# A change to a kernel

A Trainium2 kernel in raw Bass. Each change is traced through the code before it is run; then its result is given, and at the end why.

## The inputs

From the reference program:

~~~python
D_MODEL = 1024
BATCH = 1
SEQ = 256
DEPTH = 2
GRID_W = 64
CTX_LEN = 256
HEAD_DIM = 64
MIX_WIDTH = D_MODEL
RET_WIDTH = MIX_WIDTH // 4
SSD_WIDTH = MIX_WIDTH // 2
NA_WIDTH = MIX_WIDTH - RET_WIDTH - SSD_WIDTH
RET_HEADS = RET_WIDTH // HEAD_DIM
RET_DK = HEAD_DIM
SSD_HEADS = SSD_WIDTH // HEAD_DIM
SSD_HEADDIM = HEAD_DIM
SSD_GROUPS = 2
SSD_STATE = 64
SSD_CONV = 3
NA_HEADS = NA_WIDTH // HEAD_DIM
NA_WIN_ROWS = 8
NA_WIN_COLS = 16
NA_QBLOCK_COLS = 16
NA_KEY_COLS = NA_QBLOCK_COLS + NA_WIN_COLS
SCAN_CHUNK = 128
N_EXPERTS = 16
N_GROUPS = 4
EXPERTS_PER_GROUP = N_EXPERTS // N_GROUPS
TOP_K = 2
D_EXPERT = D_MODEL // 2
ROPE_BASE = 10000.0
EPS = 1e-6
IN_COLS = 4 * RET_WIDTH + 2 * SSD_WIDTH + 2 * SSD_GROUPS * SSD_STATE + 2 * SSD_HEADS + 3 * NA_WIDTH
SSD_XBC = SSD_WIDTH + 2 * SSD_GROUPS * SSD_STATE
SSD_XB = SSD_WIDTH + SSD_GROUPS * SSD_STATE
kernel_name = "hybrid_prefix_retention_ssd_natten_moe"
~~~

The reference program's inputs, by name, type and shape:

~~~text
x: float32 [1, 256, 1024]
c: float32 [1, 1024]
ctx: float32 [1, 256, 1024]
c_ctx: float32 [1024]
w_mod: float32 [2, 1024, 6144]
b_mod: float32 [2, 6144]
norm_mix: float32 [2, 1024]
norm_ffn: float32 [2, 1024]
w_in: float32 [2, 1024, 3088]
w_out: float32 [2, 1024, 1024]
ret_decay_f: float32 [2, 4]
ret_decay_b: float32 [2, 4]
ssd_conv_w: float32 [2, 3, 768]
ssd_conv_b: float32 [2, 768]
ssd_dt_bias_f: float32 [2, 8]
ssd_dt_bias_b: float32 [2, 8]
ssd_a_log_f: float32 [2, 8]
ssd_a_log_b: float32 [2, 8]
ssd_d: float32 [2, 8]
ssd_norm: float32 [2, 512]
na_q_norm: float32 [2, 64]
na_k_norm: float32 [2, 64]
na_rpb: float32 [2, 4, 15, 31]
router_w: float32 [1024, 16]
router_b: float32 [16]
w_gate: float32 [2, 16, 1024, 512]
w_up: float32 [2, 16, 1024, 512]
w_down: float32 [2, 16, 512, 1024]
~~~

## The kernel

This version passes the check below. Parts that the changes do not touch are left out, as marked.

~~~python
from contextlib import ExitStack
import math
import numpy as np
import concourse.bass as bass
from concourse import mybir
F32 = mybir.dt.float32
U32 = mybir.dt.uint32
I32 = mybir.dt.int32
ALU = mybir.AluOpType
ACT = mybir.ActivationFunctionType
AX = mybir.AxisListType
P = 128
D = 1024
KD = D // P
DEPTH = 2
GRID = 64
CTX = 256
SEQ = 256
TOK = CTX + SEQ
NT = TOK // P
HD = 64
RET_H, SSD_H, NA_H = 4, 8, 4
NH = SSD_H + RET_H
STATE = 64
NE = 16
# ... lines 26 to 29 left out
IN_PIECES = (("bc_dt", 2048, 272), ("x", 1536, 512), ("ret_qk", 0, 512), ("ret_vg", 512, 512),
             ("z", 1024, 512), ("na_qk", 2320, 512), ("na_v", 2832, 256))
CAP = P
# ... lines 33 to 39 stand in the diff
C_COS = C_MASK + 64
C_SIN = C_COS + 128
# ... lines 42 to 46 left out
L_BMOD, L_NMIX, L_NFFN, L_CW, L_CB = 0, 48, 56, 64, 82
N_COLP = 88
R_DTB, R_DEC, R_D, R_NQK, R_NORM = 0, 16, 40, 48, 560
N_ROWP = 1072
def shape_constants():
# ... lines 52 to 64 left out
    first = np.clip(q - 8, 0, GRID - 16)
    c[:, C_MASK:C_MASK + GRID] = np.where((k >= first) & (k < first + 16), 0.0, NEG)
    inv = (1.0 / (10000.0 ** (np.arange(16, dtype=np.float32) / 16))).astype(np.float32)
    for n in range(2):
        t = np.arange(P) + n * P
        for axis, pos in enumerate((t // GRID, t % GRID)):
            ang = pos[:, None].astype(np.float32) * inv
            for half in range(2):
                at = n * 64 + axis * 32 + half * 16
# ... lines 74 to 81 left out
def trunk(nc, ins, out):
    x, ctx_in = ins["x"], ins["ctx"]
    es = ExitStack()
    with es:
        sems = {}
        def S(name):
            if name not in sems:
                sems[name] = es.enter_context(nc.semaphore(name))
            return sems[name]
        def per_layer(name, l):
            T = len(tiles(l))
# ... lines 93 to 106 stand in the diff
            table.update(dict.fromkeys(("mf_dve", "mb_pool", "diag_pe"), 2 * T))
# ... lines 108 to 114 stand in the diff
        def upto(name, l, n):
            return n + sum(per_layer(name, m) for m in range(l))
        def sb(name, *shape):
            return es.enter_context(nc.sbuf_tensor(name, [P, *shape], F32))
        h = sb("h", NT, D)
        featT = sb("featT", KD, TOK)
# ... lines 121 to 131 stand in the diff
        stat2 = sb("stat2", 64)
        pw = sb("pw", 64)
# ... lines 134 to 140 stand in the diff
            n = int(np.prod(shape))
            at = cursor[0]
            cursor[0] += n
            assert cursor[0] <= ARENA
# ... lines 145 to 153 left out
        XV = carve(NT, NH * HD)
        at = cursor[0]
# ... lines 156 to 160 left out
        BCT = carve(2, TOK)
        Bt = carve(NT, P)
        retT = carve(4, TOK)
        naT = carve(4, TOK)
        at = cursor[0]
# ... lines 166 to 169 left out
        at = cursor[0]
        Hs = carve(2, NT, 384)
# ... lines 172 to 174 left out
        y2 = carve(NH, HD)
# ... lines 176 to 180 left out
        Mret = carve(RET_H, P)
# ... lines 182 to 186 left out
        at = cursor[0]
        cursor[0] = at_gate
        diag = carve(2, D)
# ... lines 190 to 192 left out
        at = cursor[0]
        dx = carve(SSD_H, HD)
        cursor[0] = at
        PT = carve(2, 4, P)
        bias = carve(NA_H, 6, GRID)
# ... lines 198 to 203 left out
        EX = carve(288)
# ... lines 205 to 212 left out
        slots = [ring[:, 0, :], ring[:, 1, :]] + [carve(SLOT) for _ in range(4)]
# ... lines 214 to 230 left out
        place = carve(NT, NE)
# ... lines 232 to 241 left out
        gathered = [Xg[:, 0, :], diag[:, 0, :]]
        back = gathered + [Yb[:, 0, :], Yb[:, 1, :]]
        ps = es.enter_context(nc.psum_tensor("ps", [P, 8, 512], F32))
        ident = const[:, C_ID:C_ID + P]
# ... lines 246 to 251 stand in the diff
            return ap.rearrange("p (g c) -> p g c", g=2)[:, :, 0:4 * n]
# ... lines 253 to 261 left out
        def spread(ap, n):
            return ap.unsqueeze(2).to_broadcast([P, ap.shape[1], n])
        def repeat(ap, n):
            return ap.unsqueeze(1).to_broadcast([P, n, ap.shape[1]])
        def tiles(l):
            return list(range(NT)) if l < DEPTH - 1 else [2, 3]
        def in_jobs(l):
            jobs = [("bc_dt", "f", 4, "A"), ("bc_dt", "f", 5, "A"), ("bc_dt", "dt", 0, "D")]
            jobs += [("x", "f", f, "A") for f in range(4)]
            jobs += [("ret_qk", "t", t, "D") for t in range(NT)]
            jobs += [("ret_vg", "t", t, "A") for t in range(NT)]
            jobs += [("z", "t", t, "A") for t in tiles(l)]
            jobs += [("na_qk", "t", t, "D") for t in range(NT)]
            jobs += [("na_v", "t", t, "D") for t in range(NT)]
            return jobs
# ... lines 277 to 283 left out
        STATE_STEPS = ((0, 0), (1, 1), (0, 1), (1, 0), (0, 2), (1, 3))
# ... lines 285 to 287 left out
        def att_units(l):
            return [(t, hd) for t in tiles(l) for hd in range(NA_H)]
        def segs(l):
            return [0, 1] if l < DEPTH - 1 else [1]
        def dve_jobs_done(l, name, i):
# ... lines 293 to 309 stand in the diff
            return r * NE + (i * 2 + c)
        def load_rounds(eng, l):
            eng.wait_ge(S("rounds_dve"), upto("rounds_dve", l, 1))
            first = 0
            for m in range(l):
                first = first + eng.value_load(rounds[0:1, m:m + 1], min_val=1, max_val=len(tiles(m)))
            return first, eng.value_load(rounds[0:1, l:l + 1], min_val=1, max_val=len(tiles(l)))
        rows_in = [nc.dram_tensor(f"ffn_rows{l}", (P * len(tiles(l)), D), F32, kind="Internal").ap() for l in range(DEPTH)]
        rows_out = [nc.dram_tensor(f"expert_rows{l}", (NO_ROW + 1, D), F32, kind="Internal").ap() for l in range(DEPTH)]
        block = es.enter_context(nc.Block())
        @block.sync
        def _(sp):
            sp.dma_start(const[:, :], ins["consts"]).then_inc(S("ld_const"), 16)
            sp.dma_start(condT[:, :, :], ins["condT"]).then_inc(S("ld_cond"), 16)
            sp.dma_start(h[:, 0:2, :], ctx_in.rearrange("(t p) d -> p t d", p=P)).then_inc(S("ld_h0"), 16)
            sp.dma_start(h[:, 2:4, :], x.rearrange("(t p) d -> p t d", p=P)).then_inc(S("ld_h1"), 16)
# ... lines 326 to 346 stand in the diff
                for half, dr0 in ((0, 5), (1, 4)):
                    for hd in range(NA_H):
                        base = ((l * NA_H + hd) * 15 + dr0) * 31 + 15 - (GRID - 1)
                        sp.dma_start(bias[64 * half:64 * half + 64, hd, :, :],
# ... lines 351 to 365 stand in the diff
                    k = 8 if j < 2 else 4
# ... lines 367 to 374 stand in the diff
                for c, j in ((0, 2), (1, 0), (1, 1), (1, 2)):
                    load_expert(c, c, j)
                sp.wait_ge(S("turn_act"), upto("turn_act", l, KD))
                sp.dma_start(rows_in[l].rearrange("(t p) d -> p t d", p=P), tokA[:, tiles(l)[0]:NT, :]
                             ).then_inc(S("f_stored"), 16)
                sp.wait_ge(S("zero_pool"), 1)
                sp.dma_start(rows_out[l][NO_ROW:NO_ROW + 1, :].rearrange("o (p c) -> (o p) c", p=P), zero8[:, :]
                             ).then_inc(X("no_row", l), 16)
                first, R = load_rounds(sp, l)
# ... lines 384 to 390 left out
            sp.wait_ge(S("h_end"), upto("h_end", DEPTH - 1, 2))
            for l in range(DEPTH):
                sp.wait_ge(X("no_row", l), 16)
            sp.dma_start(out.rearrange("(t p) d -> p t d", p=P), h[:, 2:4, :]).then_inc(S("stored"), 16)
            sp.wait_ge(S("stored"), 16)
        @block.tensor
        def _(pe):
# ... lines 398 to 417 stand in the diff
                    pe.wait_ge(S("mod_evac"), upto("mod_evac", l, 1))
                for k in range(KD):
                    if k >= 4:
                        pe.wait_ge(S(which + "_evac"), upto(which + "_evac", l, k - 3))
                    for j, t in enumerate(ts):
                        i = tr(ps[:, 1 + k % 4, P * t:P * t + P], tokA[:, t, P * k:P * k + P], ident)
                    i.then_inc(S(which + "_tr"), 1)
            def project(l):
                jobs = in_jobs(l)
                pe.wait_ge(S("a_evac"), upto("a_evac", l, KD))
# ... lines 428 to 436 stand in the diff
                        if d:
                            pe.wait_ge(S("in_dve"), upto("in_dve", l, d))
                    bank = ps[:, n % 4, :]
                    if kind == "f":
# ... lines 441 to 456 left out
            def turn_operands(l):
                jobs = in_jobs(l)
# ... lines 459 to 492 left out
            def states(l):
                pe.wait_ge(S("x_evac"), upto("x_evac", l, 5))
                pe.wait_ge(S("ret_evac"), upto("ret_evac", l, NT))
                for n, (d, t) in enumerate(STATE_STEPS):
# ... lines 497 to 499 left out
                    bank = ps[:, 3 + n % 2, :]
                    for g in range(2):
                        mm(bank[64 * g:64 * g + 64, 0:256], Bt[:, t, 64 * g:64 * g + 64],
                           VW[:, 6 * g:6 * g + 4, :], start=True, stop=True)
                    for r in range(RET_H):
                        i = mm(bank[64 * (r % 2):64 * (r % 2) + 64, 256 + 64 * (r // 2):320 + 64 * (r // 2)],
# ... lines 506 to 511 stand in the diff
                if n > 0:
# ... lines 513 to 515 left out
                for hf in range(2):
# ... lines 517 to 522 stand in the diff
                    s = slice(64 * g, 64 * g + 64)
                    mm(ps[:, 6 + g, 0:P], BCT[s, 0, c], BCT[s, 1, c], start=True, stop=True)
                for r in range(RET_H):
                    s = slice(64 * (r % 2), 64 * (r % 2) + 64)
                    o = P * (1 + r // 2)
                    i = mm(ps[:, 6 + r % 2, o:o + P], retT[s, 2 + r // 2, c], retT[s, r // 2, c],
                           start=True, stop=True)
                i.then_inc(S("sc_pe"), 1)
# ... lines 531 to 561 stand in the diff
                mm(ps[:, 6, :], GT, rf[:, 0:4, :], start=True, stop=False)
                mm(ps[:, 6, :], LT, rbk[:, 0:4, :], start=False, stop=True).then_inc(S("seg_pe"), 1)
                states(l)
                for n, t in enumerate(tiles(l)):
                    scan_tile(l, n, t)
            def attention(l):
                un = att_units(l)
                pe.wait_ge(S("comb_dve"), upto("comb_dve", l, len(tiles(l))))
                def scores(n):
                    t, hd = un[n]
# ... lines 572 to 583 left out
                def turn(n):
                    t, hd = un[n]
# ... lines 586 to 592 left out
                def values(n):
                    t, hd = un[n]
                    nk = NT if t >= 2 else 2
                    pe.wait_ge(S("pt_dve"), upto("pt_dve", l, n + 1))
                    tile = n // NA_H
# ... lines 598 to 604 stand in the diff
                scores(0)
                for n in range(N):
                    if n + 1 < N:
# ... lines 608 to 615 stand in the diff
                for k in range(KD):
                    if k >= 2:
                        pe.wait_ge(S("mixT"), upto("mixT", l, k - 1))
                    for t in ts:
                        i = tr(ps[:, 6 + k % 2, P * t:P * t + P], tokA[:, t, P * k:P * k + P], ident)
# ... lines 621 to 630 stand in the diff
                        for k in range(KD):
                            i = mm(ps[:, 4 + n % 2, :], featT[:, k, P * t:P * t + P], piece(p)[:, k, :],
                                   start=k == 0, stop=k == KD - 1)
                        i.then_inc(S("out_pe"), 1)
                        n += 1
            def gate_rows(l, which):
                pe.wait_ge(S(f"diag{which}"), upto(f"diag{which}", l, len(segs(l))))
# ... lines 638 to 661 left out
            def places(l):
                ts = tiles(l)
                pe.wait_ge(S("chosen_dve"), upto("chosen_dve", l, 1))
                of = lambda t: chosen[:, 4 * (t - ts[0]):4 * (t - ts[0]) + 4, :]
                for t in ts:
                    for u in range(ts[0], t + 1):
                        mm(ps[:, 1, NE * t:NE * t + NE], ONE if u < t else LT, of(u), start=u == ts[0], stop=u == t)
                for t in ts:
                    i = mm(ps[:, 2, 0:NE], ONE, of(t), start=t == ts[0], stop=t == ts[-1])
                i.then_inc(S("pos_pe"), 1)
            def experts(l):
# ... lines 673 to 707 left out
                def down(r, i, c):
# ... lines 709 to 712 left out
                    W = slots[3 * c + 2].rearrange("p (k c) -> p k c", k=4)
# ... lines 714 to 728 left out
                with pe.Fori(0, R) as n_round:
# ... lines 730 to 734 left out
                    pair(r, 0, False)
# ... lines 736 to 743 stand in the diff
                decay_sums(l)
# ... lines 745 to 754 left out
        def _(act):
            A = nc.scalar.activation
            chain = [0]
            def link(ins):
                chain[0] += 1
                ins.then_inc(S("act_chain"), 1)
# ... lines 761 to 766 stand in the diff
            def norm_evac(l, which, ts):
                m = 0 if which == "a" else 1
                act.wait_ge(S("modA"), upto("modA", l, 1))
                for k in range(0, KD):
                    act.wait_ge(S(which + "_tr"), upto(which + "_tr", l, k + 1))
# ... lines 772 to 778 stand in the diff
                nconv = 0
                act.wait_ge(S("pad_zero"), upto("pad_zero", l, 1))
                for n, (name, kind, i, eng) in enumerate(jobs):
                    if eng != "A":
                        continue
                    act.wait_ge(S("in_pe"), upto("in_pe", l, n + 1))
                    bank = ps[:, n % 4, :]
# ... lines 786 to 798 left out
                for n, f in enumerate((4, 5, 0, 1, 2, 3)):
                    act.wait_ge(S("conv_dve"), upto("conv_dve", l, n + 1))
                    dst = xT[:, f, :] if f < 4 else BCT[:, f - 4, :]
# ... lines 802 to 811 left out
            def turn_operands(l):
                for n, f in enumerate((4, 0, 1, 2, 3)):
                    act.wait_ge(S("x_tr"), upto("x_tr", l, n + 1))
                    src = heads(ps[:, 4 + n % 2, :], NT)
                    c = P * f + P * (f // 2)
                    dst = Bt[:, :, :] if f == 4 else XV[:, :, c:c + P]
# ... lines 818 to 828 left out
            def softplus(l):
                act.wait_ge(S("ld_rowp"), upto("ld_rowp", l, 16))
                A(nA[:, :, :], heads(rowp[:, R_DEC:R_DEC + 24], 2), ACT.Exp).then_inc(S("nA_act"), 1)
                act.wait_ge(S("dt_abs"), upto("dt_abs", l, 1))
                link(A(dta[:, :, :], dta[:, :, :], ACT.Exp, scale=-1.0))
                A(dta[:, :, :], dta[:, :, :], ACT.Ln, bias=1.0).then_inc(S("dt_ln"), 1)
            def scan(l):
                act.wait_ge(S("cum_pe"), upto("cum_pe", l, 1))
# ... lines 837 to 842 stand in the diff
                        act.wait_ge(S("mf_dve"), upto("mf_dve", l, 2 * n))
                        act.wait_ge(S("mb_pool"), upto("mb_pool", l, 2 * n))
# ... lines 845 to 856 stand in the diff
                    act.wait_ge(S("mx_dve"), upto("mx_dve", l, n + 1))
                    if n >= 2:
# ... lines 859 to 864 stand in the diff
                for k in range(KD):
                    act.wait_ge(S("mix_tr"), upto("mix_tr", l, k + 1))
                    A(featT[:, k, lo:hi], ps[:, 6 + k % 2, lo:hi], ACT.Identity).then_inc(S("mixT"), 1)
            def gate_rows(l, which):
                act.wait_ge(S(f"row{which}_pe"), upto(f"row{which}_pe", l, 1))
                for seg in segs(l):
                    A(grow[:, seg, :], flat(2 * seg, 1024), ACT.Identity).then_inc(S(f"row{which}"), 1)
# ... lines 872 to 883 left out
            def experts(l):
                first, R = load_rounds(act, l)
# ... lines 886 to 923 left out
            for l in range(DEPTH):
                if l == 0:
                    act.wait_ge(S("ld_h0"), 16)
                    act.wait_ge(S("ld_h1"), 16)
# ... lines 928 to 933 stand in the diff
                softplus(l)
# ... lines 935 to 939 left out
                act.wait_ge(S("res_dve"), upto("res_dve", l, 2 * len(tiles(l))))
# ... lines 941 to 947 left out
        def _(dve):
            V = nc.vector
            chain = [0]
            def link(ins):
                chain[0] += 1
                ins.then_inc(S("dve_chain"), 1)
                dve.wait_ge(S("dve_chain"), chain[0])
            def after(ins, name, l, n):
# ... lines 956 to 968 stand in the diff
                a = slice(ts[0], ts[0] + n)
                dve.wait_ge(S(which + "_sq"), upto(which + "_sq", l, n))
                V.tensor_scalar(stat2[:, a], stat[:, a], 1.0 / D, EPS, ALU.mult, ALU.add
                                ).then_inc(S(which + "_ms"), 1)
                dve.wait_ge(S(which + "_rs"), upto(which + "_rs", l, 1))
# ... lines 974 to 976 left out
            def project(l):
                jobs = in_jobs(l)
                for n, (name, kind, i, eng) in enumerate(jobs):
# ... lines 980 to 982 left out
                    bank = ps[:, n % 4, :]
# ... lines 984 to 993 left out
                    dst = {"ret_qk": qk, "na_qk": nqk, "na_v": nav}[name]
                    V.tensor_copy(dst[:, i, lo:hi], bank[:, lo:hi]).then_inc(S("in_dve"), 1)
            def convolve(l):
                for n, f in enumerate((4, 5, 0, 1, 2, 3)):
                    dve.wait_ge(S("in_act"), upto("in_act", l, n + 1))
# ... lines 999 to 1007 stand in the diff
                                           ).then_inc(S("conv_dve"), 1)
# ... lines 1009 to 1105 left out
            def scan_tail(l, n):
                t = tiles(l)[n]
# ... lines 1108 to 1119 stand in the diff
                dve.wait_ge(S("dx_pool"), upto("dx_pool", l, n + 1))
                link(V.tensor_tensor(ys, ys, heads(line(dx), 2), ALU.add))
                V.tensor_tensor(y2s, ys, heads(tokA[:, t, 256:768], 2), ALU.mult).then_inc(S("yz_dve"), 1)
# ... lines 1123 to 1150 left out
            def attention(l):
# ... lines 1152 to 1168 left out
                def normalise(tile):
                    t = tiles(l)[tile]
# ... lines 1171 to 1177 stand in the diff
                maximum(0)
# ... lines 1179 to 1185 left out
            def gate_diag(l, which):
                if which == 1:
                    dve.wait_ge(S("res_dve"), upto("res_dve", l, 2 * len(tiles(l))))
# ... lines 1189 to 1195 stand in the diff
                n = 0
                for half in range(N_OUT):
                    c = slice(512 * half, 512 * half + 512)
                    for t in ts:
                        dve.wait_ge(S("out_pe"), upto("out_pe", l, n + 1))
                        link(V.tensor_tensor(Pm[:, n % 2, :], grow[:, t // 2, c], ps[:, 4 + n % 2, :], ALU.mult))
                        V.tensor_tensor(h[:, t, c], h[:, t, c], Pm[:, n % 2, :], ALU.add).then_inc(S("res_dve"), 1)
                        n += 1
            def route(l):
                ts = tiles(l)
                T = len(ts)
# ... lines 1207 to 1280 left out
            def experts(l):
# ... lines 1282 to 1332 left out
                with dve.Fori(0, R) as n_round:
# ... lines 1334 to 1346 left out
                    for q in range(2 * T):
# ... lines 1348 to 1351 left out
                        V.scalar_tensor_tensor(tokA[:, t0 + t, :], back[q % 4], gate2[:, n, t0 + t:t0 + t + 1],
                                               tokA[:, t0 + t, :], ALU.mult, ALU.add).then_inc(X("acc_dve", l), 1)
                    dve.wait_ge(X("acc_dve", l), n_round * (2 * T) + 2 * T)
                dve.wait_ge(S("row1"), upto("row1", l, len(segs(l))))
                for t in ts:
                    link(V.tensor_tensor(tokA[:, t, :], tokA[:, t, :], grow[:, t // 2, :], ALU.mult))
# ... lines 1358 to 1364 stand in the diff
                log_decays(l)
# ... lines 1366 to 1371 stand in the diff
                route(l)
# ... lines 1373 to 1376 left out
        def _(pool):
            G = nc.gpsimd
            chain = [0]
            def link(ins):
                chain[0] += 1
                ins.then_inc(S("pool_chain"), 1)
                pool.wait_ge(S("pool_chain"), chain[0])
# ... lines 1384 to 1479 left out
                    pool.wait_ge(S("h_end"), upto("h_end", l - 1, len(tiles(l - 1))))
# ... lines 1481 to 1531 left out
    ins = {k[3:]: nc.dram_tensor(k, v.shape, mybir.dt.from_np(v.dtype), kind="ExternalInput").ap()
           for k, v in arrays.items()}
# ... lines 1534 to 1537 left out
~~~

## The check

Each version is built for the chip and then run in the instruction-level simulator with its race detector on. The run must end, and the outputs must be finite and agree with the reference within bounds. A version can fail by a data race, a semaphore race, a deadlock, NaN or inf, wrong values, a read of memory that it has not written, or a refusal by the build. The simulator fills memory that was never written with NaN and refuses most reads of bytes that still belong to an earlier tile. The race detector takes semaphore waits and drains, with what follows from them, as order. Queue order serves between TensorE's matmuls and transposes, except in the row-tile case below; on another engine it does not order a compute instruction's write after an earlier compute instruction's read, whatever the distance. It also counts as data races, when nothing orders them, two engines on one PSUM bank and 32-partition quadrant, reads included; two matmuls from different row tiles of one tiling mode into one bank and quadrant; and two Pool instructions in which different Q7 cores both read or both write the same 16 partitions, the cores being counted from each operand's start partition. A wait on an engine's compute instruction covers its earlier compute instructions. Most reads of SBUF or PSUM bytes last written under another tensor's name are refused, padding included.

## Change 1, to the kernel above

~~~diff
--- before.py
+++ after.py
@@ -33,7 +33,6 @@
 NO_ROW = NE * CAP
 N_MOD = 12
 N_OUT = 2
-N_STATIC = N_MOD + len(IN_PIECES) + N_OUT
 SLOT = 4096
 C_ID, C_LE, C_GT, C_GE, C_LT, C_ONE, C_DRET, C_FLIP = (P * i for i in range(8))
 C_MASK = 8 * P
@@ -93,14 +92,14 @@
             jobs = in_jobs(l)
             a, d = emptied(jobs, len(jobs))
             table = {
-                "mod_pe": N_MOD, "in_pe": len(jobs), "in_act": a, "in_dve": d, "out_pe": N_OUT * T, "res_dve": N_OUT * T,
+                "mod_pe": mod_units(l), "mod_row": mod_units(l), "in_pe": len(jobs), "in_act": a, "in_dve": d, "out_pe": N_OUT * T, "res_dve": N_OUT * T,
                 "a_sq": NT, "a_hn": NT, "a_tr": KD, "a_evac": KD, "f_sq": T, "f_hn": T, "f_tr": KD, "f_evac": KD,
                 "conv_dve": 6, "conv_act": 6, "x_tr": 5, "x_evac": 5, "ret_tr": NT, "ret_evac": NT, "rope": 2,
                 "na_sq": NT, "na_ss": NT, "na_norm": NT, "naT_tr": NT, "naT_evac": NT,
                 "rf_dve": T + 1, "rb_pool": T + 1, "seg_pe": T + 1, "e_act": T + 1,
                 "vw_dve": 6, "st_pe": 6, "h_dve": 6, "mix_tr": KD, "mixT": KD,
                 "diag0": len(segs(l)), "row0": len(segs(l)), "diag1": len(segs(l)), "row1": len(segs(l)),
-                "ld_colp": 16, "ld_rowp": 16, "ld_bias": 16 * 2 * NA_H,
+                "ld_rowp": 16, "ld_bias": 16 * 2 * NA_H,
             }
             table.update(dict.fromkeys(("sc_pe", "sl_dve", "mret_dve", "v_pool", "y_pe", "comb_dve", "dx_pool", "yz_dve",
                                         "yss_act", "gn_ms", "gn_rs", "na_out", "h_end"), T))
@@ -108,7 +107,7 @@
             table.update(dict.fromkeys(("s_pe", "mx_dve", "p_act", "pt_pe", "pt_dve", "pv_pe"), NA_H * T))
             table.update({"turn_pe": KD, "turn_act": KD, "f_stored": 16, "chosen_dve": 1, "pos_pe": 1, "rounds_dve": 1,
                           "route_dve": 1})
-            table.update(dict.fromkeys(("mod_evac", "modA", "a_ms", "a_rs", "f_ms", "f_rs", "pad_zero", "na_ms", "na_rs",
+            table.update(dict.fromkeys(("mod_turned", "mod_evac", "modA", "a_ms", "a_rs", "f_ms", "f_rs", "pad_zero", "na_ms", "na_rs",
                                         "dt_abs", "dt_ln", "nA_act", "loga", "cum_pe", "ex_act", "bias_dve", "row0_pe",
                                         "row1_pe", "rt_pe", "rt_act", "acc_zero"), 1))
             return table[name]
@@ -121,11 +120,11 @@
         tokA = sb("tokA", NT, D)
         ring = sb("ring", 2, SLOT)
         const = sb("const", N_CONST)
-        colp = sb("colp", N_COLP)
+        colp = sb("colp", DEPTH, N_COLP)
         condT = sb("condT", KD, 2)
         silT = sb("silT", KD, 2)
-        mod = sb("mod", 48, 2)
-        modA = sb("modA", 2, KD, 2)
+        mod = sb("mod", DEPTH, 48, 2)
+        modA = sb("modA", DEPTH, 2, KD, 2)
         rw = sb("rw", KD, NE)
         rb = sb("rb", NE)
         stat = sb("stat", 64)
@@ -134,7 +133,7 @@
         zero8 = sb("zero8", KD)
         slot_i = es.enter_context(nc.sbuf_tensor("slot_i", [P, 2], U32))
         rounds = es.enter_context(nc.sbuf_tensor("rounds", [P, DEPTH], I32))
-        ARENA = 30600
+        ARENA = 30368
         arena = sb("arena", ARENA)
         cursor = [0]
         def carve(*shape):
@@ -246,6 +245,12 @@
         LE, GT, GE, LT, ONE = (const[:, c:c + P] for c in (C_LE, C_GT, C_GE, C_LT, C_ONE))
         def flat(bank, n):
             return ps[:, bank:bank + (n + 511) // 512, :].rearrange("p a b -> p (a b)")[:, 0:n]
+        def scan_out(k, g, place, n=1):
+            bank, c = divmod(NH * HD * k + NH * HD // 2 * g + HD * place, 512)
+            assert c + HD * n <= 512
+            return ps[:, bank, c:c + HD * n]
+        def scan_outs(k):
+            return flat(0, 2560)[:, NH * HD * k:NH * HD * (k + 1)]
         def heads(ap, n):
             return ap.rearrange("p (a b) -> p a b", a=n)
         def ssd(ap, n=1):
@@ -293,17 +298,59 @@
             jobs = in_jobs(l)
             n = next(n for n, q in enumerate(jobs) if q[0] == name and q[2] == i and q[3] == "D")
             return emptied(jobs, n + 1)[1]
-        def piece_uses(l):
-            uses = [("mod_pe", l, n + 1) for n in range(N_MOD)]
-            jobs = in_jobs(l)
-            for name, _, _ in IN_PIECES:
-                last = max(i for i, j in enumerate(jobs) if j[0] == name)
-                uses.append(("in_pe", l, last + 1))
-            nt = len(tiles(l))
-            uses += [("out_pe", l, nt * (n + 1)) for n in range(N_OUT)]
-            return uses
-        def landed(l, n):
-            return 16 * (l * ((N_STATIC + 1 - n % 2) // 2) + n // 2 + 1)
+        def mod_width(l):
+            return 512 if l == 0 else P
+        def mod_units(l):
+            return N_MOD * 512 // mod_width(l)
+        def mod_row(l, u):
+            return ps[0:2, u % 2, :] if l == 0 else ps[0:2, 5, 0:P]
+        def mod_lag(l):
+            return 2 if l == 0 else 1
+        def mod_copy(l, u):
+            at = 512 * (u % 4)
+            return featT.rearrange("p k c -> p (k c)")[0:2, at:at + mod_width(l)]
+        def mod_columns(l):
+            return ps[:, 4, 0:96] if l == 0 else ps[:, 5, 384:480]
+        def mod_at(l, step, n, point=0):
+            if l >= DEPTH:
+                return range(0)
+            ns, na = len(STATE_STEPS) - 2, len(att_units(l - 1))
+            per_point = 2
+            first_att = ns + per_point * 3 * len(tiles(l - 1))
+            if step == "state":
+                return range(n - 2, n - 1) if n >= 2 else range(0)
+            if step == "tile":
+                at = ns + per_point * (3 * n + point)
+                return range(at, at + per_point)
+            left = mod_units(l) - first_att
+            return range(first_att + left * n // na, first_att + left * (n + 1) // na)
+        def static_pieces():
+            p = []
+            for l in range(DEPTH):
+                if l == 0:
+                    p += [("mod", 0, n) for n in range(N_MOD)]
+                p += [("in", l, n) for n in range(len(IN_PIECES))]
+                if l + 1 < DEPTH:
+                    p += [("mod", l + 1, n) for n in range(N_MOD)]
+                p += [("out", l, n) for n in range(N_OUT)]
+            return p
+        def slot_of(piece):
+            g = static_pieces().index(piece)
+            return (2, 3, 4, 0, 1)[g % 5] if g < N_MOD else g % 2
+        def landed(piece):
+            ps_ = static_pieces()
+            return 16 * sum(slot_of(q) == slot_of(piece) for q in ps_[:ps_.index(piece) + 1])
+        def use_of(piece):
+            kind, l, n = piece
+            if kind == "mod":
+                return "mod_pe", l, (n + 1) * 512 // mod_width(l)
+            if kind == "in":
+                return "in_pe", l, 1 + max(i for i, j in enumerate(in_jobs(l)) if j[0] == IN_PIECES[n][0])
+            return "out_pe", l, len(tiles(l)) * (n + 1)
+        def before(piece):
+            ps_ = static_pieces()
+            same = [q for q in ps_[:ps_.index(piece)] if slot_of(q) == slot_of(piece)]
+            return same[-1] if same else None
         def X(name, l):
             return S(f"{name}_{l}")
         def job(r, i, c=0):
@@ -326,21 +373,21 @@
             sp.dma_start(rw[:, :, :], ins["router_w"].rearrange("(k p) e -> p k e", p=P)).then_inc(S("ld_rw"), 16)
             rbt = ins["router_b"]
             sp.dma_start(rb[:, :], bass.AP(rbt.tensor, 0, [[0, P], [1, NE]])).then_inc(S("ld_rb"), 16)
-            def source(l, n):
-                if n < N_MOD:
-                    return ins["w_mod"][l, :, 512 * n:512 * (n + 1)]
-                if n < N_MOD + len(IN_PIECES):
-                    _, c, w = IN_PIECES[n - N_MOD]
-                    return ins["w_in"][l, :, c:c + w]
-                c = 512 * (n - N_MOD - len(IN_PIECES))
-                return ins["w_out"][l, :, c:c + 512]
-            def load_static(l, n):
-                src = source(l, n)
-                w = src.shape[1]
-                dst = slots[n % 2][:, 0:KD * w].rearrange("p (k c) -> p k c", k=KD)
-                sp.dma_start(dst, src.rearrange("(k p) c -> p k c", p=P)).then_inc(S(f"piece{n % 2}"), 16)
+            for l in range(DEPTH):
+                sp.dma_start(colp[:, l, :], ins["colp"][l]).then_inc(S("ld_colp"), 16)
+            def load_static(piece):
+                kind, l, n = piece
+                if kind == "mod":
+                    src = ins["w_mod"][l, :, 512 * n:512 * (n + 1)]
+                elif kind == "in":
+                    _, c, w = IN_PIECES[n]
+                    src = ins["w_in"][l, :, c:c + w]
+                else:
+                    src = ins["w_out"][l, :, 512 * n:512 * (n + 1)]
+                k = slot_of(piece)
+                dst = slots[k][:, 0:KD * src.shape[1]].rearrange("p (k c) -> p k c", k=KD)
+                sp.dma_start(dst, src.rearrange("(k p) c -> p k c", p=P)).then_inc(S(f"piece{k}"), 16)
             def small(l):
-                sp.dma_start(colp[:, :], ins["colp"][l]).then_inc(S("ld_colp"), 16)
                 rp = ins["rowp"]
                 sp.dma_start(rowp, bass.AP(rp.tensor, l * N_ROWP, [[0, P], [1, N_ROWP]])).then_inc(S("ld_rowp"), 16)
                 rpb = ins["na_rpb"]
@@ -351,15 +398,20 @@
                                      bass.AP(rpb.tensor, base, [[1, 64], [31, 6], [1, 64]])
                                      ).then_inc(S("ld_bias"), 16)
             for l in range(DEPTH):
-                uses = piece_uses(l)
                 nt = len(tiles(l))
+                mine = [q for q in static_pieces() if l == (max(q[1] - 1, 0) if q[0] == "mod" else q[1])]
                 if l > 0:
-                    sp.wait_ge(S("h_end"), upto("h_end", l - 1, len(tiles(l - 1))))
-                small(l)
-                for n in range(N_STATIC):
-                    if n >= 2:
-                        sp.wait_ge(S(uses[n - 2][0]), upto(*uses[n - 2]))
-                    load_static(l, n)
+                    sp.wait_ge(S("up_pe"), (first + R) * NE)
+                for m, piece in enumerate(mine):
+                    if l > 0 and m == 2:
+                        sp.wait_ge(S("h_end"), upto("h_end", l - 1, len(tiles(l - 1))))
+                        small(l)
+                    if before(piece) is not None and not (l > 0 and m < 2):
+                        name, ll, value = use_of(before(piece))
+                        sp.wait_ge(S(name), upto(name, ll, value))
+                    load_static(piece)
+                    if l == 0 and m == 4:
+                        small(l)
                 def load_expert(e, c, j):
                     slot = 3 * c + j
                     src = (ins["w_gate"], ins["w_up"], ins["w_down"])[j]
@@ -367,8 +419,9 @@
                     dst = slots[slot].rearrange("p (k c) -> p k c", k=k)
                     w = src[l, e] if isinstance(e, int) else src[l, bass.ds(e, 1)].rearrange("o r c -> (o r) c")
                     sp.dma_start(dst, w.rearrange("(k p) c -> p k c", p=P)).then_inc(S(f"slot{slot}"), 16)
-                for n in (N_STATIC - 2, N_STATIC - 1):
-                    sp.wait_ge(S(uses[n][0]), upto(*uses[n]))
+                for n in range(N_OUT):
+                    name, ll, value = use_of(("out", l, n))
+                    sp.wait_ge(S(name), upto(name, ll, value))
                 load_expert(0, 0, 0)
                 load_expert(0, 0, 1)
                 sp.wait_ge(S("na_out"), upto("na_out", l, nt))
@@ -398,20 +451,36 @@
             mm = nc.tensor.matmul
             tr = nc.tensor.transpose
             pe.wait_ge(S("ld_const"), 16)
-            def piece(n, w=512):
-                return slots[n % 2][:, 0:KD * w].rearrange("p (k c) -> p k c", k=KD)
+            def piece(q, w=512):
+                return slots[slot_of(q)][:, 0:KD * w].rearrange("p (k c) -> p k c", k=KD)
+            def turn_mod(l, u):
+                w = mod_width(l)
+                for f in range(w // P):
+                    c = 2 * (u * w // P + f)
+                    i = tr(mod_columns(l)[:, c:c + 2], mod_copy(l, u)[:, P * f:P * f + P], ident[0:2, 0:2])
+                return i
+            def mod_unit(l, u):
+                n, c = divmod(u * mod_width(l), 512)
+                if c == 0:
+                    pe.wait_ge(S(f"piece{slot_of(('mod', l, n))}"), landed(("mod", l, n)))
+                if u >= mod_lag(l):
+                    pe.wait_ge(S("mod_row"), upto("mod_row", l, u - mod_lag(l) + 1))
+                    turn_mod(l, u - mod_lag(l))
+                for k in range(KD):
+                    i = mm(mod_row(l, u), silT[:, k, :], piece(("mod", l, n))[:, k, c:c + mod_width(l)],
+                           start=k == 0, stop=k == KD - 1)
+                i.then_inc(S("mod_pe"), 1)
+            def mod_end(l):
+                n = mod_units(l)
+                pe.wait_ge(S("mod_row"), upto("mod_row", l, n))
+                for u in range(n - mod_lag(l), n):
+                    i = turn_mod(l, u)
+                i.then_inc(S("mod_turned"), 1)
             def modulation(l):
                 pe.wait_ge(S("sil"), 1)
-                if l > 0:
-                    pe.wait_ge(S("h_end"), upto("h_end", l - 1, len(tiles(l - 1))))
-                for n in range(N_MOD):
-                    pe.wait_ge(S(f"piece{n % 2}"), landed(l, n))
-                    for f in range(4):
-                        c = 4 * n + f
-                        for k in range(KD):
-                            i = mm(ps[:, 0, 2 * c:2 * c + 2], piece(n)[:, k, P * f:P * f + P], silT[:, k, :],
-                                   start=k == 0, stop=k == KD - 1)
-                    i.then_inc(S("mod_pe"), 1)
+                for u in range(mod_units(l)):
+                    mod_unit(l, u)
+                mod_end(l)
             def norm_transpose(l, which, ts):
                 pe.wait_ge(S(which + "_hn"), upto(which + "_hn", l, len(ts)))
                 if which == "a":
@@ -428,9 +497,9 @@
                 for n, (name, kind, i, _) in enumerate(jobs):
                     p = [q[0] for q in IN_PIECES].index(name)
                     w = IN_PIECES[p][2]
-                    W = piece(N_MOD + p, w)
+                    W = piece(("in", l, p), w)
                     if n == 0 or jobs[n - 1][0] != name:
-                        pe.wait_ge(S(f"piece{(N_MOD + p) % 2}"), landed(l, N_MOD + p))
+                        pe.wait_ge(S(f"piece{slot_of(('in', l, p))}"), landed(("in", l, p)))
                     if n >= 4:
                         a, d = emptied(jobs, n - 3)
                         pe.wait_ge(S("in_act"), upto("in_act", l, a))
@@ -506,6 +575,8 @@
                                qk[:, t, 256 + 64 * r:320 + 64 * r], VW[:, 6 * (r % 2) + 4 + r // 2, :],
                                start=True, stop=True)
                     i.then_inc(S("st_pe"), 1)
+                    for u in mod_at(l + 1, "state", n):
+                        mod_unit(l + 1, u)
             def scan_tile(l, n, t):
                 pe.wait_ge(S("rf_dve"), upto("rf_dve", l, n + 2))
                 pe.wait_ge(S("rb_pool"), upto("rb_pool", l, n + 2))
@@ -517,6 +588,8 @@
                     mm(ps[:, 6 + hf, :], GT, rf[:, 4 * hf:4 * hf + 4, :], start=True, stop=False)
                     i = mm(ps[:, 6 + hf, :], LT, rbk[:, 4 * hf:4 * hf + 4, :], start=False, stop=True)
                 i.then_inc(S("seg_pe"), 1)
+                for u in mod_at(l + 1, "tile", n, 0):
+                    mod_unit(l + 1, u)
                 pe.wait_ge(S("e_act"), upto("e_act", l, n + 2))
                 c = slice(P * t, P * t + P)
                 for g in range(2):
@@ -531,31 +604,36 @@
                 if n > 0:
                     pe.wait_ge(S("comb_dve"), upto("comb_dve", l, n))
                 for d in dirs_of(t):
-                    b = 2 + 2 * d
                     pe.wait_ge(S("h_dve"), upto("h_dve", l, 6))
                     for g in range(2):
                         s = slice(64 * g, 64 * g + 64)
-                        mm(ps[:, b + g, 0:256], BCT[s, 1, c], Hs[s, d, t, 0:256], start=True, stop=True)
+                        for place in (0, 2):
+                            mm(scan_out(1 + d, g, place, 2), BCT[s, 1, c], Hs[s, d, t, HD * place:HD * (place + 2)],
+                               start=True, stop=True)
                     for r in range(RET_H):
                         s = slice(64 * (r % 2), 64 * (r % 2) + 64)
-                        mm(ps[:, b + r % 2, 256 + 64 * (r // 2):320 + 64 * (r // 2)], retT[s, r // 2, c],
+                        mm(scan_out(1 + d, r % 2, 4 + r // 2), retT[s, r // 2, c],
                            Hs[s, d, t, 256 + 64 * (r // 2):320 + 64 * (r // 2)], start=True, stop=True)
+                for u in mod_at(l + 1, "tile", n, 1):
+                    mod_unit(l + 1, u)
                 pe.wait_ge(S("v_pool"), upto("v_pool", l, n + 1))
                 for g in range(2):
                     pe.wait_ge(S("mf_dve"), upto("mf_dve", l, 2 * n + g + 1))
                     pe.wait_ge(S("mb_pool"), upto("mb_pool", l, 2 * n + g + 1))
                     for j in range(4):
                         hd = 4 * g + j
-                        o = ps[:, g, 64 * j:64 * j + 64]
+                        o = scan_out(0, g, j)
                         mm(o, Mf[:, g, j, :], Vf[:, hd, :], start=True, stop=False)
                         i = mm(o, Mb[:, g, j, :], Vb[:, hd, :], start=False, stop=True)
                     i.then_inc(S("diag_pe"), 1)
                 pe.wait_ge(S("mret_dve"), upto("mret_dve", l, n + 1))
                 for r in range(RET_H):
                     g, o = r // 2, 256 + 64 * (r % 2)
-                    i = mm(ps[:, g, o:o + 64], Mret[:, r, :], XV[:, t, 384 * g + o:384 * g + o + 64],
+                    i = mm(scan_out(0, g, 4 + r % 2), Mret[:, r, :], XV[:, t, 384 * g + o:384 * g + o + 64],
                            start=True, stop=True)
                 i.then_inc(S("y_pe"), 1)
+                for u in mod_at(l + 1, "tile", n, 2):
+                    mod_unit(l + 1, u)
             def scan(l):
                 pe.wait_ge(S("rf_dve"), upto("rf_dve", l, 1))
                 pe.wait_ge(S("rb_pool"), upto("rb_pool", l, 1))
@@ -598,7 +676,7 @@
                     if n % NA_H == 0 and tile >= 2:
                         pe.wait_ge(S("na_out"), upto("na_out", l, tile - 1))
                     for b in range(nk):
-                        i = mm(ps[:, 4 + tile % 2, 64 * hd:64 * hd + 64], PT[:, n % 2, b, :],
+                        i = mm(ps[:, 4 + 2 * (tile % 2), 64 * hd:64 * hd + 64], PT[:, n % 2, b, :],
                                nav[:, b, 64 * hd:64 * hd + 64], start=b == 0, stop=b == nk - 1)
                     i.then_inc(S("pv_pe"), 1)
                 N = len(un)
@@ -608,8 +686,12 @@
                         scores(n + 1)
                     if n >= 1:
                         values(n - 1)
+                    for u in mod_at(l + 1, "unit", n):
+                        mod_unit(l + 1, u)
                     turn(n)
                 values(N - 1)
+                if l + 1 < DEPTH:
+                    mod_end(l + 1)
             def output(l):
                 ts = tiles(l)
                 pe.wait_ge(S("na_out"), upto("na_out", l, len(ts)))
@@ -621,10 +703,12 @@
                     i.then_inc(S("mix_tr"), 1)
                 gate_rows(l, 0)
                 pe.wait_ge(S("mixT"), upto("mixT", l, KD))
+                if l + 1 < DEPTH:
+                    pe.wait_ge(S("mod_evac"), upto("mod_evac", l + 1, 1))
                 n = 0
                 for half in range(N_OUT):
-                    p = N_MOD + len(IN_PIECES) + half
-                    pe.wait_ge(S(f"piece{p % 2}"), landed(l, p))
+                    p = ("out", l, half)
+                    pe.wait_ge(S(f"piece{slot_of(p)}"), landed(p))
                     for t in ts:
                         if n >= 2:
                             pe.wait_ge(S("res_dve"), upto("res_dve", l, n - 1))
@@ -736,8 +820,8 @@
                     with pe.Fori(1, NE // 2 - 1) as i:
                         pair(r, i, False)
                     pair(r, NE // 2 - 1, True)
+            modulation(0)
             for l in range(DEPTH):
-                modulation(l)
                 norm_transpose(l, "a", range(NT))
                 project(l)
                 turn_operands(l)
@@ -761,6 +845,10 @@
                 act.wait_ge(S("act_chain"), chain[0])
             act.wait_ge(S("ld_cond"), 16)
             A(silT[:, :, :], condT[:, :, :], ACT.Silu).then_inc(S("sil"), 1)
+            def mod_rows(l, units):
+                for u in units:
+                    act.wait_ge(S("mod_pe"), upto("mod_pe", l, u + 1))
+                    A(mod_copy(l, u), mod_row(l, u), ACT.Identity).then_inc(S("mod_row"), 1)
             def square_rows(l, which, ts):
                 for t in ts:
                     A(tokA[:, t, :], h[:, t, :], ACT.Square, accum_out=stat[:, t:t + 1]).then_inc(S(which + "_sq"), 1)
@@ -772,7 +860,7 @@
                     for n, seg in enumerate((segs(l) if which == 'f' else [0, 1])):
                         c = slice(CTX * seg, CTX * seg + CTX)
                         i = A(featT[:, k, c], ps[:, 1 + k % 4, c], ACT.Identity,
-                              scale=modA[:, m, k, seg:seg + 1], bias=mod[:, 24 * m + k, seg:seg + 1])
+                              scale=modA[:, l, m, k, seg:seg + 1], bias=mod[:, l, 24 * m + k, seg:seg + 1])
                     i.then_inc(S(which + "_evac"), 1)
             def project(l):
                 jobs = in_jobs(l)
@@ -837,6 +925,8 @@
                 A(EX, ps[:, 2, 0:288], ACT.Exp).then_inc(S("ex_act"), 1)
                 act.wait_ge(S("seg_pe"), upto("seg_pe", l, 1))
                 A(Eret[:, :, :], heads(ps[:, 6, :], 4), ACT.Exp).then_inc(S("e_act"), 1)
+                for n in range(len(STATE_STEPS)):
+                    mod_rows(l + 1, mod_at(l + 1, "state", n))
                 def decays(n):
                     act.wait_ge(S("seg_pe"), upto("seg_pe", l, n + 2))
                     if n > 0:
@@ -845,12 +935,18 @@
                     A(E[:, :, :], heads(flat(6, 1024), SSD_H), ACT.Exp).then_inc(S("e_act"), 1)
                 ts = tiles(l)
                 decays(0)
+                for point in range(3):
+                    mod_rows(l + 1, mod_at(l + 1, "tile", 0, point))
                 for n in range(len(ts)):
                     if n + 1 < len(ts):
                         decays(n + 1)
+                        mod_rows(l + 1, mod_at(l + 1, "tile", n + 1, 0))
                     act.wait_ge(S("yz_dve"), upto("yz_dve", l, n + 1))
                     A(heads(sq, 2), ssd(line(y2), HD), ACT.Square,
                       accum_out=stat[:, 8 + n:9 + n]).then_inc(S("yss_act"), 1)
+                    if n + 1 < len(ts):
+                        for point in (1, 2):
+                            mod_rows(l + 1, mod_at(l + 1, "tile", n + 1, point))
             def attention(l):
                 for n, (t, hd) in enumerate(att_units(l)):
                     keys = TOK if t >= 2 else CTX
@@ -859,6 +955,7 @@
                         act.wait_ge(S("pt_pe"), upto("pt_pe", l, n - 1))
                     A(Pm[:, n % 2, 0:keys], ps[:, n % 2, 0:keys], ACT.Exp, bias=nmx[:, n:n + 1],
                       accum_out=nsum[:, n:n + 1]).then_inc(S("p_act"), 1)
+                    mod_rows(l + 1, mod_at(l + 1, "unit", n))
             def mixT(l):
                 ts = tiles(l)
                 lo, hi = P * ts[0], P * ts[-1] + P
@@ -928,6 +1025,8 @@
                 else:
                     act.wait_ge(S("h_end"), upto("h_end", l - 1, NT))
                 square_rows(l, "a", range(NT))
+                if l == 0:
+                    mod_rows(0, range(mod_units(0)))
                 norm_evac(l, "a", range(NT))
                 project(l)
                 na_norm(l)
@@ -956,13 +1055,13 @@
                 ins.then_inc(S(name), 1)
                 dve.wait_ge(S(name), upto(name, l, n))
             def modulation(l):
-                dve.wait_ge(S("ld_colp"), upto("ld_colp", l, 16))
-                dve.wait_ge(S("mod_pe"), upto("mod_pe", l, N_MOD))
-                after(V.tensor_tensor(mod[:, :, :], heads(ps[:, 0, 0:96], 48),
-                                      spread(colp[:, L_BMOD:L_BMOD + 48], 2), ALU.add), "mod_evac", l, 1)
+                dve.wait_ge(S("ld_colp"), 16 * DEPTH)
+                dve.wait_ge(S("mod_turned"), upto("mod_turned", l, 1))
+                after(V.tensor_tensor(mod[:, l, :, :], heads(mod_columns(l), 48),
+                                      spread(colp[:, l, L_BMOD:L_BMOD + 48], 2), ALU.add), "mod_evac", l, 1)
                 for m, c in ((0, L_NMIX), (1, L_NFFN)):
-                    i = V.scalar_tensor_tensor(modA[:, m, :, :], mod[:, 24 * m + 8:24 * m + 16, :], 1.0,
-                                               spread(colp[:, c:c + 8], 2), ALU.add, ALU.mult)
+                    i = V.scalar_tensor_tensor(modA[:, l, m, :, :], mod[:, l, 24 * m + 8:24 * m + 16, :], 1.0,
+                                               spread(colp[:, l, c:c + 8], 2), ALU.add, ALU.mult)
                 i.then_inc(S("modA"), 1)
             def norm_rows(l, which, ts):
                 n = len(ts)
@@ -999,9 +1098,9 @@
                     full = l < DEPTH - 1 or f != 5
                     dst = heads(xT[:, f, :] if f < 4 else BCT[:, f - 4, :], 2)
                     sg = slice(0, 2) if full else slice(1, 2)
-                    w = [colp[:, L_CW + 3 * f + j:L_CW + 3 * f + j + 1] for j in range(3)]
+                    w = [colp[:, l, L_CW + 3 * f + j:L_CW + 3 * f + j + 1] for j in range(3)]
                     src = [xpad[:, f, sg, j:j + CTX] for j in range(3)]
-                    link(V.tensor_scalar(dst[:, sg, :], src[0], w[0], colp[:, L_CB + f:L_CB + f + 1],
+                    link(V.tensor_scalar(dst[:, sg, :], src[0], w[0], colp[:, l, L_CB + f:L_CB + f + 1],
                                          ALU.mult, ALU.add))
                     link(V.scalar_tensor_tensor(dst[:, sg, :], src[1], w[1], dst[:, sg, :], ALU.mult, ALU.add))
                     V.scalar_tensor_tensor(dst[:, sg, :], src[2], w[2], dst[:, sg, :], ALU.mult, ALU.add
@@ -1108,12 +1207,12 @@
                 dve.wait_ge(S("y_pe"), upto("y_pe", l, n + 1))
                 ds = dirs_of(t)
                 places = lambda v: v.rearrange("p (g h) c -> p g h c", g=2)
-                bank2 = lambda b: ps[:, b:b + 2, 0:384].rearrange("p g (h c) -> p g h c", h=6)
+                outs = lambda k: scan_outs(k).rearrange("p (g h c) -> p g h c", g=2, h=6)
                 for k, d in enumerate(ds):
                     at = 48 * d + NH * t
-                    link(V.tensor_tensor(places(y if k == 0 else y2), bank2(2 + 2 * d),
+                    link(V.tensor_tensor(places(y if k == 0 else y2), outs(1 + d),
                                          spread2(heads(EX[:, at:at + NH], 2), HD), ALU.mult))
-                after(V.tensor_tensor(places(y), places(y), bank2(0), ALU.add), "comb_dve", l, n + 1)
+                after(V.tensor_tensor(places(y), places(y), outs(0), ALU.add), "comb_dve", l, n + 1)
                 if len(ds) == 2:
                     link(V.tensor_tensor(y[:, :, :], y[:, :, :], y2[:, :, :], ALU.add))
                 ys, y2s = ssd(line(y), HD), ssd(line(y2), HD)
@@ -1171,7 +1270,7 @@
                     c = slice(NA_H * tile, NA_H * tile + NA_H)
                     dve.wait_ge(S("pv_pe"), upto("pv_pe", l, NA_H * (tile + 1)))
                     link(V.reciprocal(nrec[:, c], nsum[:, c]))
-                    o = V.tensor_tensor(heads(tokA[:, t, 768:1024], NA_H), heads(ps[:, 4 + tile % 2, 0:256], NA_H),
+                    o = V.tensor_tensor(heads(tokA[:, t, 768:1024], NA_H), heads(ps[:, 4 + 2 * (tile % 2), 0:256], NA_H),
                                         spread(nrec[:, c], HD), ALU.mult)
                     o.then_inc(S("na_out"), 1)
                 N = len(un)
@@ -1189,7 +1288,7 @@
                 for seg in segs(l):
                     c = 24 * which + 16
                     V.tensor_tensor(heads(diag[:, seg, :], KD), repeat(ident, KD),
-                                    spread(mod[:, c:c + 8, seg], P), ALU.mult).then_inc(S(f"diag{which}"), 1)
+                                    spread(mod[:, l, c:c + 8, seg], P), ALU.mult).then_inc(S(f"diag{which}"), 1)
             def residual(l):
                 dve.wait_ge(S("row0"), upto("row0", l, len(segs(l))))
                 ts = tiles(l)
@@ -1358,7 +1457,8 @@
                     V.tensor_tensor(h[:, t, :], h[:, t, :], tokA[:, t, :], ALU.add).then_inc(S("h_end"), 1)
             dve.wait_ge(S("ld_const"), 16)
             for l in range(DEPTH):
-                modulation(l)
+                if l == 0:
+                    modulation(0)
                 norm_rows(l, "a", range(NT))
                 project(l)
                 na_norm(l)
@@ -1366,6 +1466,8 @@
                 scan(l)
                 attention(l)
                 gate_diag(l, 0)
+                if l + 1 < DEPTH:
+                    modulation(l + 1)
                 residual(l)
                 norm_rows(l, "f", tiles(l))
                 gate_diag(l, 1)
~~~

### Trace

1. Hunks in order.
- `N_STATIC` goes. The table gains `mod_row` and `mod_turned`, and `ld_colp` leaves it.
- `colp`, `mod` and `modA` gain a layer axis. `ARENA` goes from 30600 to 30368.
- `scan_out` and `scan_outs` pack the scan outputs into banks 0 to 4.
- New or rewritten helpers include `mod_row` (banks 0, 1 or 5), `mod_copy` (inside `featT`), `mod_columns` (bank 4 or 5), `mod_at`, `slot_of`, `landed`, `use_of`, `before`.
- SP loads both `colp` layers on one semaphore, uses slots 2, 3, 4 early, and moves `small(l)`.
- PE gains `turn_mod`, `mod_unit` and `mod_end`. Layer 1 units are spread over states, tiles and attention.
- `scan_tile` and `scan_tail` use the packed outputs. The `values` and `normalise` banks become 4 and 6.
- `output` waits for `mod_evac`.
- ACT gains `mod_rows`. DVE `modulation(l + 1)` follows `gate_diag(l, 0)`.

2. Space. `colp` grows by 88 floats, `mod` by 96 and `modA` by 32, which is 216. The arena shrinks by 232, so the total falls. Whether `cursor[0] <= ARENA` holds depends on carves that are left out.

3. Unit counts. For l=1, `mod_units` = 48, ns = 4 and first_att = 4 + 2·3·4 = 28. States give units 0 to 3, tiles give 4 to 27, and the 16 attention units share the other 20, ending at 47. Both engines cover 0 to 47 in ascending order. For l+1 = 2, `mod_at` returns an empty range.

4. Packed scan outputs, offset 768k + 384g + 64·place.
- k=0: g=0 is bank 0, columns 0:384. g=1 places 0, 1 are bank 0, columns 384:512. g=1 places 2 to 5 are bank 1, columns 0:256.
- k=1 (d=0): g=0 place 0 has offset 768, which is bank 1, columns 256:384. Place 2 has offset 896, bank 1, columns 384:512. Places 4, 5 are bank 2, columns 0:128. g=1 place 0 has offset 1152, which is bank 2, columns 128:256. Place 2 is bank 2, 256:384. Places 4, 5 are bank 2, 384:512.
- k=2 (d=1): g=0 is bank 3, columns 0:384. g=1 place 0 has offset 1920, which is bank 3, columns 384:512. The rest is bank 4, 0:256.

The assert holds in every case, and bank 5 is free. The groups in k=0 open and close pair by pair, so no `start=True` clears the bits of an open group.

5. Do two row tiles now meet in one bank? The state matmuls take `s = slice(64 * g, 64 * g + 64)` on both operands, `BCT[s, 1, c]` and `Hs[s, d, t, ...]`. With K=64, g=0 is row tile 0 and g=1 is row tile 64. All outputs span 128 partitions, so all four quadrants are written. The old lines wrote `ps[:, b + g, ...]` and `ps[:, b + r % 2, ...]`, which gave each row tile its own bank.

For d=0 the new sequence is:
- g=0 writes bank 1 twice.
- g=1 writes bank 2 twice, from row tile 64.
- r=0 calls `scan_out(1, 0, 4)`, offset 1024, bank 2, columns 0:64, from `retT[0:64]`, row tile 0.
- r=1 is offset 1408, bank 2, row tile 64. r=2 is offset 1088, bank 2, row tile 0. r=3 is offset 1472, bank 2, row tile 64.

For d=1, g=0 place 2 writes bank 3, columns 128:256, from row tile 0. The next matmul, g=1 place 0, writes bank 3, columns 384:512, from row tile 64. Then r=0 writes bank 3 from row tile 0.

6. Does anything order these matmuls? The only wait in the loop is `pe.wait_ge(S("h_dve"), ...)` at the head of each d. It waits on VectorE and comes before the group. None of these matmuls carries a `then_inc`, and nothing waits on one between them. The Trainium skill, "PSUM — Partial Sum Buffer", states that different row tiles cannot use one bank at the same time, that software must synchronise them, and that such writes raised the collision error when measured, whatever the columns. The check counts two matmuls from different row tiles of one tiling mode into one bank and quadrant as a data race. Both tiles here have K=64 and 128 output columns. `dirs_of` is left out, but either direction produces the pair, and `scan_tail` needs at least one direction for `y`. The conflict is present on every schedule, at the first scan tile of layer 0 that has a direction.

7. Layer 0 modulation comes earlier, so it is traced next. Unit u writes bank u%2 after `mod_row >= u - 1`, which covers the ACT read for unit u−2 of that bank. ACT writes `mod_copy` slot u%4 after `mod_pe >= u + 1`. The transpose of copy u−4 was issued in unit u−2, ahead of that matmul, so it is covered. Bank 4 is read by DVE after `mod_turned`. `norm_evac` overwrites `featT` after `a_tr`, which follows `mod_end` on PE. The transposes read `featT[0:2]` columns that `mod_rows` wrote under the same name. These accesses are ordered.

8. Slots. g = 0 to 11 map to 2, 3, 4, 0, 1, 2, 3, 4, 0, 1, 2, 3. In-piece 0 has g=12, slot 0, and `before` gives g=8, so SP waits for `mod_pe >= 9`. Each reload waits for the use of the slot's previous piece, so one DMA is in flight per semaphore and `landed` counts match. Slots 2 to 4 are arena carves. Whether they overlap `rowp` and `bias`, which `small(0)` loads at m=4 with no wait on `mod_pe`, depends on carves that are left out. `ld_colp` is waited at 32, the full count of both DMAs.

9. Bank 5 in layer 1's units. Unit u waits for `mod_row >= u`, so ACT's read is finished before the transpose and the matmul. The next ACT read waits for `mod_pe`. A `start=True` clears bits and not data, so columns 384:480 survive. `output` overwrites bank 5 only after `mod_evac`. Earlier reads of bank 5 in `turn_operands` are covered by `x_evac >= 5` in `states`. Some other users of bank 5 are left out.

10. Deadlock across ACT and PE. PE unit 3 needs `mod_row >= 3`, and ACT supplies it after `e_act`, which needs only the first `seg_pe`. ACT copies tile 0's units after `decays(0)`, and PE reaches them through DVE and Pool waits. For tile n+1, ACT runs point 0, then waits for `yz_dve` n+1, which depends on `y_pe` of tile n, already issued. PE's point 1 first unit needs only point 0 copies. In attention, units precede `turn(n)` and their copies follow `p_act` n. No cycle shows in the printed lines.

11. `sp.wait_ge(S("up_pe"), (first + R) * NE)` uses registers from the previous layer. The increments of `up_pe` are left out. This wait comes after layer 0's scan in any case.

12. Weighing. Steps 7 to 10 close on the printed lines, apart from arena overlaps and the arena assert, which cannot be seen. The row-tile conflict of steps 5 and 6 in banks 2 and 3 is certain on every schedule and is met in layer 0's `scan_tile`. The forecast is a data race in the form of a PSUM bank conflict between TensorE row tiles.

Verdict before the run: it fails with a data race (chance of passing: 6 in 100).

### Result

The version failed with a data race.

~~~text
PsumBankConflict: PSUM bank conflict (core 0): PE WRITE(ps) and the earlier PE WRITE(ps) both use PSUM bank 3, partitions 0-31, and nothing orders them: the earlier instruction is PE instruction #576 and engine PE is only synchronized with PE instructions through #559. PSUM collision: two Tensor Engine matmuls from different row tiles (stationary operands at SBUF partitions 0 and 64, tiling mode 64x128) write the same PSUM bank quadrant (partitions 0-127 and 0-127) without ordering. The PE array runs different row tiles of one tiling mode concurrently; on trn2 this is NRT error 1004 (PSUM_COLLISION) at 4 or more fp32 columns per matmul and silently wrong sums at 1-2 columns.
Prior Instruction I-1011 :  PE Matmult out=[dt.float32@ps_set+1664:[[4096, 128], [1, 128]]] in=[dt.float32@arena_set+17536:[[30368, 64], [1, 128]], dt.float32@arena_set+8704:[[30368, 64], [1, 128]]] start_tensor_calc=True stop_tensor_calc=True tile_size=(64, 128) tile_position=(0, 0) 
Current Instruction I-1012 :  PE Matmult out=[dt.float32@ps_set+1920:[[4096, 128], [1, 128]]] in=[dt.float32@arena_set+1960960:[[30368, 64], [1, 128]], dt.float32@arena_set+1952256:[[30368, 64], [1, 128]]] start_tensor_calc=True stop_tensor_calc=True tile_size=(64, 128) tile_position=(64, 0) 
~~~

## Trying a fix

Steps 5 and 6 found this. Offsets 1664 (I-1011, `tile_position=(0, 0)`) and 1920 (I-1012, `tile_position=(64, 0)`) are bank 3, columns 128 and 384: d=1, g=0 place 2, then g=1 place 0. Each row tile needs its own banks.

~~~diff
--- before.py
+++ after.py
@@ -247,9 +247,13 @@
             return ps[:, bank:bank + (n + 511) // 512, :].rearrange("p a b -> p (a b)")[:, 0:n]
         def scan_out(k, g, place, n=1):
-            bank, c = divmod(NH * HD * k + NH * HD // 2 * g + HD * place, 512)
+            at = NH * HD // 2 * g if k == 0 else NH * HD * (1 + g) + NH * HD // 2 * (k - 1)
+            bank, c = divmod(at + HD * place, 512)
             assert c + HD * n <= 512
             return ps[:, bank, c:c + HD * n]
         def scan_outs(k):
-            return flat(0, 2560)[:, NH * HD * k:NH * HD * (k + 1)]
+            if k == 0:
+                return heads(flat(0, NH * HD), 2)
+            w = NH * HD // 2
+            return heads(flat(0, 2560)[:, NH * HD:3 * NH * HD], 2)[:, :, w * (k - 1):w * k]
         def heads(ap, n):
             return ap.rearrange("p (a b) -> p a b", a=n)
@@ -1208,5 +1212,5 @@
                 ds = dirs_of(t)
                 places = lambda v: v.rearrange("p (g h) c -> p g h c", g=2)
-                outs = lambda k: scan_outs(k).rearrange("p (g h c) -> p g h c", g=2, h=6)
+                outs = lambda k: scan_outs(k).rearrange("p g (h c) -> p g h c", h=6)
                 for k, d in enumerate(ds):
                     at = 48 * d + NH * t
~~~

Row tile 0 now fills offsets 768 to 1535, banks 1 and 2; row tile 64 fills 1536 to 2303, banks 3 and 4. Full-height matmuls share bank 1 with row tile 0, in another tiling mode. No output crosses a bank, bank 5 stays free, and the DVE view follows the same offsets. The risk is a fault hidden later: slot overlaps, the `up_pe` count, or an attention bank in left-out lines. A pass is more likely than not. Chance of passing: 77 in 100.

The patched version passed the check.

The run confirms that the new offsets remove the conflict in banks 2 and 3 and that no further fault was hidden behind it; the patched version was not run on a chip. The patch cures the fault. It adds no wait and gives up nothing of the change: five banks for the scan outputs, bank 5 free. "Each row tile needs its own banks" leaves out another cure, a wait or an explicit drain between the matmuls.

## Why change 1 failed

The rule comes from the message and from the Trainium skill, "PSUM — Partial Sum Buffer": matmuls from different row tiles of one tiling mode must not write one bank and quadrant unordered. The kernel before the change wrote `ps[:, b + g, ...]` and `ps[:, b + r % 2, ...]`, one bank per row tile in each direction.

A chip would be harmed: at 128 columns the message and the skill both give error 1004.

The trace in hindsight. The trace's forecast was right, and step 5 decided it: it named the two matmuls of the reported pair, and its columns recount correctly. The run met the d=1 pair first; the d=0 conflict in bank 2 was never reported, and the patched version removes it too.

Step 6, "whatever the columns", overstates: the skill gives error 1004 at 4 or more fp32 columns and silently wrong sums at 1 to 2. Step 10, "needs only the first `seg_pe`", leaves out a wait: ACT's `scan` first waits on `cum_pe`. Step 12, "Steps 7 to 10 close on the printed lines, apart from arena overlaps and the arena assert", is false: step 9 itself leaves the other users of bank 5 open.

Steps 2, 6, 8, 9 and 11 rested on left-out lines. The patched version keeps the arena size, the slots, bank 5 and the `up_pe` wait, so the arena assert holds at the build, and the other doubts close in the simulator only.

To carry over. When a change repacks matmul outputs across PSUM banks, compute the bank of each output and the start partition of its operands. Matmuls from different row tiles of one tiling mode that write the same 32-partition quadrants need separate banks, or a wait or an explicit drain between them; disjoint columns do not separate them.
